# A change to a kernel

A Trainium2 kernel in Tile for eight cores. Each change is traced through the code before it is run; then its result is given, and at the end why.

## The inputs

From the reference program:

~~~python
D_MODEL = 1024
BATCH = 1
SEQ = 1024
DEPTH = 2
MIX_WIDTH = D_MODEL
CONV_CH = MIX_WIDTH // 2
CONV_WIDTH = 31
SG_CH = MIX_WIDTH - CONV_CH
SG_HEADS = 4
SG_HEAD_DIM = SG_CH // SG_HEADS
SG_CHUNK = 128
IN_AB = 2 * CONV_CH + 2 * SG_CH
DIFF_HEAD_DIM = 64
DIFF_HEADS = D_MODEL // (2 * DIFF_HEAD_DIM)
Q_BLOCK = 128
N_BUCKETS = 32
MAX_DISTANCE = 128
D_FF = 4 * D_MODEL
N_EVEN = (DEPTH + 1) // 2
N_ODD = DEPTH // 2
RMS_EPS = 1e-6
LN_EPS = 1e-5
SUBLN_EPS = 1e-5
kernel_name = "hybrid_conv_gmlp_diffattn_adaln_encoder"
_drawn_inputs = setup_float32
def setup_float32(seed: int = 0) -> dict:
    key = jax.random.key(0)
    ks = iter(jax.random.split(key, 40))
    nrm = lambda shape, s: jax.random.normal(next(ks), shape, jnp.float32) * s
    gain = lambda shape: 1.0 + nrm(shape, 0.02)
    D = D_MODEL
    return {
        "x": nrm((BATCH, SEQ, D), 1.0),
        "c": nrm((BATCH, D), 1.0),
        "mix_norm_g": gain((DEPTH, D)),
        "mix_mod_w": nrm((DEPTH, D, 3 * D), 0.5 * D ** -0.5),
        "mix_mod_b": nrm((DEPTH, 3 * D), 0.02),
        "ab_w_in": nrm((N_EVEN, D, IN_AB), D ** -0.5),
        "conv_w": nrm((N_EVEN, CONV_WIDTH, CONV_CH), CONV_WIDTH ** -0.5),
        "conv_b": nrm((N_EVEN, CONV_CH), 0.02),
        "conv_ln_g": gain((N_EVEN, CONV_CH)),
        "conv_ln_b": nrm((N_EVEN, CONV_CH), 0.02),
        "sg_ln_g": gain((N_EVEN, SG_CH)),
        "sg_ln_b": nrm((N_EVEN, SG_CH), 0.02),
        "sg_w": nrm((N_EVEN, SG_HEADS, SG_CHUNK, SG_CHUNK), SG_CHUNK ** -0.5),
        "sg_b": nrm((N_EVEN, SG_HEADS, SG_CHUNK), 0.02),
        "ab_w_out": nrm((N_EVEN, MIX_WIDTH, D), MIX_WIDTH ** -0.5),
        "attn_w_qkv": nrm((N_ODD, D, 3 * D), D ** -0.5),
        "lam_q1": nrm((N_ODD, DIFF_HEAD_DIM), 0.1),
        "lam_k1": nrm((N_ODD, DIFF_HEAD_DIM), 0.1),
        "lam_q2": nrm((N_ODD, DIFF_HEAD_DIM), 0.1),
        "lam_k2": nrm((N_ODD, DIFF_HEAD_DIM), 0.1),
        "subln_g": gain((N_ODD, 2 * DIFF_HEAD_DIM)),
        "attn_w_out": nrm((N_ODD, D, D), D ** -0.5),
        "rel_bias_table": nrm((N_BUCKETS, DIFF_HEADS), 0.2),
        "mlp_norm_g": gain((DEPTH, D)),
        "mlp_mod_w": nrm((DEPTH, D, 3 * D), 0.5 * D ** -0.5),
        "mlp_mod_b": nrm((DEPTH, 3 * D), 0.02),
        "mlp_w1": nrm((DEPTH, D, D_FF), D ** -0.5),
        "mlp_w2": nrm((DEPTH, D_FF, D), D_FF ** -0.5),
        "final_norm_g": gain((D,)),
    }
def setup_float32(seed=0):
    import zlib
    import numpy as np
    out = dict(_drawn_inputs(seed))
    spreads = {}
    factors = {'mix_norm_g': 8.0,
     'conv_b': 64.0,
     'conv_ln_g': 64.0,
     'conv_ln_b': 64.0,
     'sg_ln_g': 8.0,
     'sg_ln_b': 8.0,
     'sg_b': 8.0,
     'lam_q1': 3.654,
     'lam_q2': 5.672,
     'lam_k2': 4.53,
     'subln_g': 64.0,
     'rel_bias_table': 28.517,
     'mlp_norm_g': 4.735,
     'final_norm_g': 7.55}
    for name, (base, spread) in spreads.items():
        noise = np.random.default_rng([zlib.crc32(name.encode()), seed]).standard_normal(out[name].shape)
        drawn = base * np.exp(spread * noise) if base else spread * noise
        out[name] = __import__('jax').numpy.asarray(drawn.astype(out[name].dtype))
    for name, factor in factors.items():
        out[name] = (out[name] * factor).astype(out[name].dtype)
    return out
def setup_inputs():
    return {k: jnp.asarray(v).astype(jnp.bfloat16) for k, v in setup_float32(0).items()}
~~~

## The kernel

This version passes the check below. Parts that the changes do not touch are left out, as marked.

~~~python
import math
import ml_dtypes
import numpy as np
import concourse.bass as bass
from concourse import mybir
from concourse.replica_groups import get_hbm_peer
G = [list(range(8))]
BF = mybir.dt.bfloat16
F16 = mybir.dt.float16
F32 = mybir.dt.float32
ALU = mybir.AluOpType
AF = mybir.ActivationFunctionType
# ... lines 13 to 35 left out
def kernel(tc, ins, outs):
    nc = tc.nc
    out = outs[0]
    pid = nc.partition_id()
    prev_id = (pid + 7) % 8
    next_id = (pid + 1) % 8
    ident_d = nc.inline_tensor(np.eye(128).astype(ml_dtypes.bfloat16), name="c_ident")
    onehot_d = nc.inline_tensor(bucket_onehot(), name="c_onehot")
    mask_d = nc.inline_tensor(halo_mask(), name="c_halomask")
    def pair_exchange(dst, src, _n=[0]):
        _n[0] += 1
        with tc.collective(replica_groups=G, shared_outs=[dst], sems=1, stream=f"px{_n[0]}") as cc:
            (recv,) = cc.sems
            n = 0
            for arm in tc.SwitchCoreId([mybir.EngineType.Pool], n=128):
                peer = get_hbm_peer(arm.pa)
                n = bin(peer.peer_dma_mask).count("1")
                cc.remote_dma(
                    dst, src, remote_sem=recv, pid=peer.peer_pid,
# ... lines 55 to 57 left out
    def allgather(dst, src, pattern="R p f -> S p R f"):
        with tc.collective(replica_groups=G, shared_outs=[dst], sems=1) as cc:
            (recv,) = cc.sems
            inc = cc.remote_dma_broadcast_einops(dst, src, remote_sem=recv, repeat=pattern)
            cc.wait_inc(recv, inc, acquire=[dst])
    with tc.sbuf_pool(name="main", bufs=1) as pool, tc.sbuf_pool(name="wk", bufs=2) as wk, \
# ... lines 64 to 101 stand in the diff
            for c in (1, 0):
                t[c] = chunk(f"{key}{c}", 4, 1024)
# ... lines 104 to 176 stand in the diff
            for m in range(8):
                t = wk.tile([128, 128], F32, name="ht", tag="ht", bufs=3)
                nc.vector.scalar_tensor_tensor(t[:], xt[:, m, :], gs[s][:, m:m + 1], r[:], op0=ALU.mult, op1=ALU.mult)
                if m % 2 == 0:
                    nc.scalar.activation(dst[:, m, :], t[:], AF.Identity, bias=sh[s][:, m:m + 1])
                else:
                    nc.vector.tensor_scalar_add(dst[:, m, :], t[:], sh[s][:, m:m + 1])
        def load_mlp(l):
            w1, w2 = [], []
            w1v = ins["mlp_w1"][l].rearrange("(k p) n -> p k n", p=128)
            w2v = ins["mlp_w2"][l].rearrange("(f p) n -> p f n", p=128)
            for c in range(4):
                w1.append(chunk(f"w1_{l}_{c}", 8, 512))
                nc.sync.dma_start(out=w1[c][:], in_=w1v[:, :, c * 512:(c + 1) * 512])
            for c in range(4):
# ... lines 192 to 198 stand in the diff
            pair_exchange(hP[:], hO[:])
            hidO = mp_.tile([128, 16, 128], BF, name=f"hidO{l}")
            hidP = mp_.tile([128, 16, 128], BF, name=f"hidP{l}")
            def up(h, hid, g):
                p = ps.tile([128, 4, 128], F32, name="up", tag="b1")
                for i in range(4):
                    for k in range(8):
                        nc.tensor.matmul(p[:, i, :], w1[g][:, k, i * 128:(i + 1) * 128], h[:, k, :],
                                         start=(k == 0), stop=(k == 7))
                t = mp_.tile([128, 4, 128], F16, name="rl", tag="rl", bufs=2)
                nc.scalar.activation(t[:], p[:], AF.Relu)
                nc.vector.tensor_tensor(hid[:, g * 4:(g + 1) * 4, :], t[:], t[:], op=ALU.mult)
            for g in (0, 1):
                up(hO, hidO, g)
            for g in range(4):
# ... lines 214 to 219 stand in the diff
                p = ps.tile([128, 4, 128], F32, name="dnp", tag="b1")
                for i in range(4):
                    m = g * 4 + i
                    for f in range(16):
                        nc.tensor.matmul(p[:, i, :], w2[f // 4][:, f % 4, m * 128:(m + 1) * 128], hidP[:, f, :],
                                         start=(f == 0), stop=(f == 15))
                nc.scalar.activation(ys[:, g * 4:(g + 1) * 4, :], p[:], AF.Copy)
            pair_exchange(yr[:], ys[:])
            ss2 = ps.tile([128, 128], F32, name="ss", tag="ss", bufs=1)
            for m in range(8):
                p = ps.tile([128, 128], F32, name="dno", tag="b1")
                for f in range(16):
                    nc.tensor.matmul(p[:], w2[f // 4][:, f % 4, m * 128:(m + 1) * 128], hidO[:, f, :],
                                     start=(f == 0), stop=(f == 15))
                t = mp_.tile([128, 128], F32, name="yt", tag="yt", bufs=8)
                nc.vector.scalar_tensor_tensor(t[:], yr[:, m, :], gate[s][:, m:m + 1], xt[:, m, :],
                                               op0=ALU.mult, op1=ALU.add)
                nc.vector.scalar_tensor_tensor(xnew[:, m, :], p[:], gate[s][:, m:m + 1], t[:],
                                               op0=ALU.mult, op1=ALU.add)
# ... lines 239 to 322 stand in the diff
            st = mx.tile([128, 8], F32, name="st")
# ... lines 324 to 335 stand in the diff
            nc.vector.tensor_tensor(vn[:], vn[:], sglg[:], op=ALU.mult)
            nc.vector.tensor_tensor(vn[:], vn[:], sglb[:], op=ALU.add)
# ... lines 338 to 344 stand in the diff
            uu = mx.tile([128, 4, 128], F32, name="uu")
            nc.vector.scalar_tensor_tensor(uu[:], eu[:], 1.0, pu[:], op0=ALU.add, op1=ALU.mult)
            psg = ps.tile([128, 4, 128], F32, name="psg", tag="b1")
            for g in range(4):
# ... lines 349 to 370 stand in the diff
            for b in range(4):
                s_ = mx.tile([128, 128], F32, name="sgm", bufs=2)
                nc.scalar.activation(s_[:], pcT[:, b, :], AF.Sigmoid, scale=vecT[:, 40 + b:41 + b], bias=vecT[:, 44 + b:45 + b])
                l_ = mx.tile([128, 128], F32, name="lin", bufs=2)
# ... lines 375 to 396 stand in the diff
                for i, k in enumerate((4, 5, 6, 7, 0, 1, 2, 3)):
                    nc.tensor.matmul(py[:], w_out[k // 4][:, k % 4, m * 128:(m + 1) * 128], catT[:, k, :],
                                     start=(i == 0), stop=(i == 7))
                nc.vector.scalar_tensor_tensor(xT1[:, m, :], py[:], gate[0][:, m:m + 1], xT[:, m, :],
# ... lines 401 to 417 stand in the diff
        with tc.collective(replica_groups=G, shared_outs=[big[:]], sems=4) as cc:
            for c in range(4):
                inc = cc.remote_dma_broadcast_einops(
                    big[:, :, 2 * c:2 * c + 2, :], hA[:, 2 * c:2 * c + 2, :], remote_sem=cc.sems[c],
                    repeat="R p k f -> S p R k f")
                cc.wait_inc(cc.sems[c], inc, acquire=[big[:, :, 2 * c:2 * c + 2, :]])
        with tc.sbuf_pool(name="at", bufs=1, reuse_waits="tile") as at:
            qT = at.tile([128, 8, 128], F16, name="qT")
            kT = at.tile([128, 8, 128], F16, name="kT")
            vv = at.tile([128, 8, 128], BF, name="vv")
            nlam = at.tile([128, 1], F32, name="nlam")
            with tc.psum_pool(name="psB", bufs=8) as ps:
# ... lines 430 to 446 left out
                for hh in range(2):
                    pv2 = ps.tile([128, 4, 128], F32, name="pv2", tag="b1")
                    for i in range(4):
                        for k in range(8):
                            nc.tensor.matmul(pv2[:, i, :], big[:, hh * 4 + i, k, :], wq[:, k, 2, :],
                                             start=(k == 0), stop=(k == 7))
                    nc.scalar.activation(vv[:, hh * 4:(hh + 1) * 4, :], pv2[:], AF.Copy)
            oT = at.tile([128, 8, 128], BF, name="oT")
# ... lines 455 to 461 stand in the diff
                    for j in range(2):
                        S = ps.tile([128, 1024], F32, name="S", tag="S", bufs=2)
# ... lines 464 to 499 stand in the diff
                inc = cc.remote_dma_broadcast_einops(oall[:], oT[:], remote_sem=recv, rearrange="R P S F -> S P R F")
                cc.wait_inc(recv, inc, acquire=[oall[:]])
        xT3 = pool.tile([128, 8, 128], F32, name="xT3", tag="xB")
        with tc.psum_pool(name="psD", bufs=7) as ps, tc.sbuf_pool(name="mlp1", bufs=1, reuse_waits="tile") as mp_:
            ss3 = ps.tile([128, 128], F32, name="ss", tag="ss", bufs=1)
            for m in range(8):
                py = ps.tile([128, 128], F32, name="py", tag="b1")
# ... lines 507 to 526 left out
        for h in range(2):
            eng = nc.sync if h == 0 else nc.scalar
            eng.dma_start(out=out[0].rearrange("(r p) f -> p r f", p=128)[:, h * 4:(h + 1) * 4, :], in_=fin[:, h * 4:(h + 1) * 4, :])
~~~

## The check

Each version is built for the chip and then run in the instruction-level simulator with its race detector on. The run must end, and the outputs must be finite and agree with the reference within bounds. A version can fail by a data race, a semaphore race, a deadlock, NaN or inf, wrong values, a read of memory that it has not written, or a refusal by the build. The simulator fills memory that was never written with NaN and refuses most reads of bytes that still belong to an earlier tile. Tile gives a tile its slot at its first write; tiles of one tag take their slots in the order in which the code first writes them, while other ready work may be reordered; a deadlock over slots is found when the kernel is built.

## Change 1, to the kernel above

~~~diff
--- before.py
+++ after.py
@@ -64,38 +64,53 @@
             tc.tile_pool(name="dr", bufs=1, space=bass.MemoryType.DRAM) as dpool:
         mx_guard = tc.sbuf_pool(name="mx", bufs=1)
         mx = mx_guard.__enter__()
-        x_own = mx.tile([128, 1024], BF, name="x_own")
-        nc.sync.dma_start(out=x_own[:], in_=ins["x"][0, bass.ds(pid * 128, 128), :])
+        def after(inst, other):
+            tc.add_manual_dep(inst.ins, other.ins.name, mybir.DependencyInfo(
+                mybir.DependencyClass.Sync, mybir.DependencyReason.DATA), reason="load order")
         cT = pool.tile([128, 8], BF, name="cT")
         nc.scalar.dma_start(out=cT[:], in_=ins["c"][0, :].rearrange("(p k) -> p k", k=8))
         ident = pool.tile([128, 128], BF, name="ident")
         nc.scalar.dma_start(out=ident[:], in_=ident_d[:])
-        ident16 = pool.tile([128, 128], F16, name="ident16")
-        nc.gpsimd.tensor_copy(ident16[:], ident[:])
         modw = {}
         modbr = {}
         def load_mod(s, key, l):
             t = wk.tile([128, 8, 384], BF, name="modw", tag="modw", bufs=2)
-            nc.sync.dma_start(out=t[:], in_=ins[key + "_mod_w"][l].rearrange("(p k) n -> p k n", k=8))
+            i = nc.sync.dma_start(out=t[:], in_=ins[key + "_mod_w"][l].rearrange("(p k) n -> p k n", k=8))
             modw[s] = t
+            return i
         load_mod(0, "mix", 0)
+        modb_t = {}
+        for key in ("mix", "mlp"):
+            t = pool.tile([1, 768], BF, name=f"modb_{key}")
+            nc.scalar.dma_start(out=t[:], in_=ins[key + "_mod_b"].rearrange("(o l) n -> o (l n)", o=1))
+            modb_t[key] = t
         for s, (key, l) in enumerate([("mix", 0), ("mlp", 0), ("mix", 1), ("mlp", 1)]):
-            t = pool.tile([1, 384], BF, name=f"modb{s}")
-            nc.scalar.dma_start(out=t[:], in_=ins[key + "_mod_b"][l:l + 1, :])
-            modbr[s] = t
-        x_halo = mx.tile([30, 1024], BF, name="x_halo")
-        nc.sync.dma_start(out=x_halo[0:15, :], in_=ins["x"][0, bass.ds(prev_id * 128 + 113, 15), :])
-        nc.sync.dma_start(out=x_halo[15:30, :], in_=ins["x"][0, bass.ds(next_id * 128, 15), :])
-        mask = pool.tile([128, 2], F32, name="mask")
-        nc.sync.dma_start(out=mask[:], in_=mask_d[bass.ds(pid, 1), :, :].rearrange("o p t -> p (o t)"))
+            modbr[s] = modb_t[key][:, l * 384:(l + 1) * 384]
+        convw = mx.tile([124, 128], BF, name="convw")
+        nc.scalar.dma_start(out=convw[:], in_=ins["conv_w"][0].rearrange("t (b c) -> (t b) c", c=128))
+        x_own = mx.tile([128, 1024], BF, name="x_own")
+        nc.sync.dma_start(out=x_own[:], in_=ins["x"][0, bass.ds(pid * 128, 128), :])
+        vecA = mx.tile([16, 128], BF, name="vecA")
+        nc.sync.dma_start(out=vecA[:], in_=ins["mix_norm_g"].rearrange("l (k p) -> (l k) p", p=128))
+        x_halo = mx.tile([48, 1024], BF, name="x_halo")
+        nc.vector.memset(x_halo[:], 0.0)
+        nc.sync.dma_start(out=x_halo[0:16, :], in_=ins["x"][0, bass.ds(prev_id * 128 + 112, 16), :])
+        nc.sync.dma_start(out=x_halo[32:48, :], in_=ins["x"][0, bass.ds(next_id * 128, 16), :])
         def chunk(name, a, b):
             return wk.tile([128, a, b], BF, name=name, tag="wb", bufs=12)
         w_in = {}
         w_in_v = ins["ab_w_in"][0].rearrange("(k p) n -> p k n", p=128)
-        for c in (0, 1, 3, 2):
+        def load_in(c):
             w_in[c] = chunk(f"w_in{c}", 8, 512)
-            nc.sync.dma_start(out=w_in[c][:], in_=w_in_v[:, :, c * 512:(c + 1) * 512])
-        load_mod(1, "mlp", 0)
+            return nc.sync.dma_start(out=w_in[c][:], in_=w_in_v[:, :, c * 512:(c + 1) * 512])
+        load_in(0)
+        mask = pool.tile([128, 2], F32, name="mask")
+        nc.sync.dma_start(out=mask[:], in_=mask_d[bass.ds(pid, 1), :, :].rearrange("o p t -> p (o t)"))
+        convb = mx.tile([1, 512], BF, name="convb")
+        nc.sync.dma_start(out=convb[:], in_=ins["conv_b"][:, :])
+        sgb = mx.tile([1, 512], BF, name="sgb")
+        nc.sync.dma_start(out=sgb[:], in_=ins["sg_b"].rearrange("l g p -> l (g p)"))
+        load_in(1)
         def load_out(key):
             v = ins[key][0].rearrange("(k p) n -> p k n", p=128)
             t = {}
@@ -104,73 +119,63 @@
                 nc.sync.dma_start(out=t[c][:], in_=v[:, c * 4:c * 4 + 4, :])
             return t
         diag = [chunk(f"diag{b}", 31, 128) for b in range(4)]
-        w_out = load_out("ab_w_out")
-        convw = mx.tile([124, 128], BF, name="convw")
-        nc.scalar.dma_start(out=convw[:], in_=ins["conv_w"][0].rearrange("t (b c) -> (t b) c", c=128))
-        vecs = mx.tile([49, 128], BF, name="vecs")
-        nc.scalar.dma_start(out=vecs[0:16, :], in_=ins["mix_norm_g"].rearrange("l (k p) -> (l k) p", p=128))
-        nc.scalar.dma_start(out=vecs[16:32, :], in_=ins["mlp_norm_g"].rearrange("l (k p) -> (l k) p", p=128))
-        nc.scalar.dma_start(out=vecs[32:40, :], in_=ins["final_norm_g"].rearrange("(k p) -> k p", p=128))
-        nc.scalar.dma_start(out=vecs[40:44, :], in_=ins["conv_ln_g"].rearrange("l (k p) -> (l k) p", p=128))
-        nc.scalar.dma_start(out=vecs[44:48, :], in_=ins["conv_ln_b"].rearrange("l (k p) -> (l k) p", p=128))
-        nc.scalar.dma_start(out=vecs[48:49, :], in_=ins["subln_g"][:, :])
-        convb = mx.tile([1, 512], BF, name="convb")
-        nc.scalar.dma_start(out=convb[:], in_=ins["conv_b"][:, :])
-        sgb = mx.tile([1, 512], BF, name="sgb")
-        nc.scalar.dma_start(out=sgb[:], in_=ins["sg_b"].rearrange("l g p -> l (g p)"))
-        sgw = mx.tile([128, 4, 128], BF, name="sgw")
-        nc.scalar.dma_start(out=sgw[:], in_=ins["sg_w"][0].rearrange("g p q -> p g q"))
-        sglg = mx.tile([128, 512], BF, name="sglg")
-        nc.scalar.dma_start(out=sglg[:], in_=ins["sg_ln_g"][0:1, :].to_broadcast([128, 512]))
-        sglb = mx.tile([128, 512], BF, name="sglb")
-        nc.scalar.dma_start(out=sglb[:], in_=ins["sg_ln_b"][0:1, :].to_broadcast([128, 512]))
-        lamv = pool.tile([128, 4, 64], BF, name="lamv")
-        for i, nm in enumerate(["lam_q1", "lam_k1", "lam_q2", "lam_k2"]):
-            nc.scalar.dma_start(out=lamv[:, i, :], in_=ins[nm][0:1, :].to_broadcast([128, 64]))
-        tabc = pool.tile([32, 1], BF, name="tabc")
-        nc.scalar.dma_start(out=tabc[:], in_=ins["rel_bias_table"][:, :])
-        onehot = mx.tile([32, 2048], BF, name="onehot")
-        nc.scalar.dma_start(out=onehot[:], in_=onehot_d[:])
         ones = pool.tile([128, 128], BF, name="ones")
         nc.vector.memset(ones[:], 1.0)
         eps6 = pool.tile([128, 1], F32, name="eps6")
         nc.vector.memset(eps6[:], 1e-6)
         mhalf = pool.tile([128, 1], F32, name="mhalf")
         nc.vector.memset(mhalf[:], -0.5)
+        ident16 = pool.tile([128, 128], F16, name="ident16")
+        nc.vector.tensor_copy(ident16[:], ident[:])
+        dummy = pool.tile([1, 2], F32, name="dummy")
+        def preload(func):
+            nc.scalar.activation(dummy[:, 1:2], eps6[0:1, :], func)
         gs = {}
         sh = {}
         gate = {}
         xT = pool.tile([128, 8, 128], F32, name="xT0", tag="xA")
         vecT = pool.tile([128, 49], F32, name="vecT")
-        def compute_mod(s, ps):
-            mp = ps.tile([128, 3], F32, name="mp", tag="b1")
-            for j in range(3):
-                for k in range(8):
-                    nc.tensor.matmul(mp[:, j:j + 1], modw[s][:, k, j * 128:(j + 1) * 128], cact[:, k:k + 1],
-                                     start=(k == 0), stop=False)
-                nc.tensor.matmul(mp[:, j:j + 1], modbr[s][:, j * 128:(j + 1) * 128], ones[0:1, 0:1],
-                                 start=False, stop=True)
-            mine = pool.tile([128, 3], F32, name=f"mine{s}")
+        mod_ev = {}
+        def compute_mods(ss, ps):
+            n = len(ss)
+            mp = ps.tile([128, 3 * n], F32, name="mp", tag="b1")
+            for q, s in enumerate(ss):
+                for j in range(3):
+                    o = mp[:, 3 * q + j:3 * q + j + 1]
+                    for k in range(8):
+                        nc.tensor.matmul(o, modw[s][:, k, j * 128:(j + 1) * 128], cact[:, k:k + 1],
+                                         start=(k == 0), stop=False)
+                    nc.tensor.matmul(o, modbr[s][:, j * 128:(j + 1) * 128], ones[0:1, 0:1],
+                                     start=False, stop=True)
+            mine = pool.tile([128, 3 * n], F32, name=f"mine{ss[0]}")
             nc.vector.tensor_copy(mine[:], mp[:])
-            ev = pool.tile([128, 8, 3], F32, name=f"mod{s}")
+            ev = pool.tile([128, 8, 3 * n], F32, name=f"mod{ss[0]}")
             allgather(ev[:], mine[:])
-            flat = ev[:].rearrange("p r j -> p (r j)")
+            for q, s in enumerate(ss):
+                mod_ev[s] = (ev, q, n)
+        def finish_mod(s):
+            ev, q, n = mod_ev[s]
+            if n == 1:
+                flat = ev[:].rearrange("p r j -> p (r j)")
+            else:
+                t = pool.tile([128, 24], F32, name=f"modf{s}")
+                nc.vector.tensor_copy(t[:].rearrange("p (r j) -> p r j", j=3), ev[:, :, 3 * q:3 * q + 3])
+                flat = t[:]
             sh[s] = flat[:, 0:8]
             gate[s] = flat[:, 16:24]
             goff = {0: 0, 1: 16, 2: 8, 3: 24}[s]
             g = pool.tile([128, 8], F32, name=f"gs{s}")
-            nc.vector.scalar_tensor_tensor(g[:], flat[:, 8:16], 1.0, vecT[:, goff:goff + 8],
-                                           op0=ALU.add, op1=ALU.mult)
+            i = nc.vector.scalar_tensor_tensor(g[:], flat[:, 8:16], 1.0, vecT[:, goff:goff + 8],
+                                               op0=ALU.add, op1=ALU.mult)
             gs[s] = g
+            return i
         def square_sum(ss, xt, m):
             sq = wk.tile([128, 128], BF, name="sq", tag="sq", bufs=3)
             nc.scalar.activation(sq[:], xt[:, m, :], AF.Square)
             nc.tensor.matmul(ss[:], ones[:], sq[:], start=(m == 0), stop=(m == 7))
         def rstd_from(ss):
-            lnv = wk.tile([128, 128], F32, name="lnv", tag="lnv", bufs=1)
-            nc.scalar.activation(lnv[:], ss[:], AF.Ln, bias=eps6[:], scale=1.0 / 1024)
             r = wk.tile([128, 128], F32, name="rT", tag="rT", bufs=1)
-            nc.scalar.activation(r[:], lnv[:], AF.Exp, scale=-0.5)
+            nc.scalar.activation(r[:], ss[:], AF.Abs_reciprocal_sqrt, bias=eps6[:], scale=1.0 / 1024)
             return r
         def modulate_T(dst, xt, ss, s):
             r = rstd_from(ss)
@@ -192,7 +197,7 @@
                 w2.append(chunk(f"w2_{l}_{c}", 4, 1024))
                 nc.sync.dma_start(out=w2[c][:], in_=w2v[:, c * 4:(c + 1) * 4, :])
             return w1, w2
-        def mlp(mp_, ps, l, s, xt, ss, w1, w2, xnew):
+        def mlp(mp_, ps, l, s, xt, ss, w1, w2, xnew, middle=None):
             hO = mp_.tile([128, 8, 128], F16, name=f"hO{l}")
             hP = pool.tile([128, 8, 128], F16, name=f"hP{l}", tag="hP")
             modulate_T(hO, xt, ss, s)
@@ -214,6 +219,8 @@
                 up(hP, hidP, g)
             for g in (2, 3):
                 up(hO, hidO, g)
+            if middle is not None:
+                middle()
             ys = mp_.tile([128, 8, 128], BF if l else F16, name=f"ys{l}")
             yr = pool.tile([128, 8, 128], BF if l else F16, name=f"yr{l}", tag="yr")
             for g in range(2):
@@ -239,84 +246,140 @@
                 square_sum(ss2, xnew, m)
             return ss2
         with tc.psum_pool(name="psA", bufs=7) as ps:
+            preload(AF.Sigmoid)
             sig_c = pool.tile([128, 8], F32, name="sig_c")
             nc.scalar.activation(sig_c[:], cT[:], AF.Sigmoid)
             cact = pool.tile([128, 8], F16, name="cact")
             nc.vector.tensor_tensor(cact[:], cT[:], sig_c[:], op=ALU.mult)
-            vp = ps.tile([128, 49], BF, name="vp", tag="b1")
-            nc.tensor.transpose(vp[:], vecs[:], ident[0:49, 0:49])
-            nc.vector.tensor_copy(vecT[:], vp[:])
-            compute_mod(0, ps)
+            cwp = ps.tile([128, 124], BF, name="cwp", tag="b1")
+            nc.tensor.transpose(cwp[:], convw[:], ident[0:124, 0:124])
+            cwT = mx.tile([128, 124], F32, name="cwT")
+            nc.vector.tensor_copy(cwT[:], cwp[:])
+            def build_diag(eng, b, lo, hi):
+                for t in range(lo, hi):
+                    i = t * 4 + b
+                    if eng is nc.scalar:
+                        nc.scalar.activation(diag[b][:, t, :], ident[:], AF.Copy, scale=cwT[:, i:i + 1])
+                    else:
+                        eng.tensor_scalar_mul(diag[b][:, t, :], ident[:], cwT[:, i:i + 1])
+            build_diag(nc.vector, 0, 0, 10)
+            vp = ps.tile([128, 16], BF, name="vp", tag="b1")
+            nc.tensor.transpose(vp[:], vecA[:], ident[0:16, 0:16])
+            nc.vector.tensor_copy(vecT[:, 0:16], vp[:])
+            compute_mods([0], ps)
             def row_rstd(dst, ss, n, eps, rows):
                 nc.vector.tensor_scalar(dst, ss, 1.0 / n, eps, op0=ALU.mult, op1=ALU.add)
                 nc.gpsimd.tensor_tensor(dst, dst, mhalf[0:rows, :], op=ALU.pow)
             junk = mx.tile([128, 1024], BF, name="junk")
             ssx = mx.tile([128, 1], F32, name="ssx")
             nc.scalar.activation(junk[:], x_own[:], AF.Square, accum_out=ssx[:])
-            ssh = mx.tile([30, 1], F32, name="ssh")
-            junkh = mx.tile([30, 1024], BF, name="junkh")
+            ssh = mx.tile([48, 1], F32, name="ssh")
+            junkh = mx.tile([48, 1024], BF, name="junkh")
             nc.scalar.activation(junkh[:], x_halo[:], AF.Square, accum_out=ssh[:])
             rx = mx.tile([128, 1], F32, name="rx")
             row_rstd(rx[:], ssx[:], 1024, 1e-6, 128)
-            rh = mx.tile([30, 1], F32, name="rh")
-            row_rstd(rh[:], ssh[:], 1024, 1e-6, 30)
+            rh = mx.tile([48, 1], F32, name="rh")
+            row_rstd(rh[:], ssh[:], 1024, 1e-6, 48)
             xr = mx.tile([128, 1024], F16, name="xr")
             nc.vector.tensor_scalar_mul(xr[:], x_own[:], rx[:])
-            xrh = mx.tile([30, 1024], F16, name="xrh")
+            xrh = mx.tile([48, 1024], F16, name="xrh")
             nc.vector.tensor_scalar_mul(xrh[:], x_halo[:], rh[:])
-            pT = ps.tile([128, 8, 128], F16, name="pT", tag="b1")
-            for m in range(8):
-                nc.tensor.transpose(pT[:, m, :], xr[:, m * 128:(m + 1) * 128], ident16[:])
-            pH = ps.tile([128, 8, 30], F16, name="pH", tag="b1")
-            for m in range(8):
-                nc.tensor.transpose(pH[:, m, :], xrh[:, m * 128:(m + 1) * 128], ident16[0:30, 0:30])
-            pX = ps.tile([128, 8, 128], BF, name="pX", tag="b1")
-            for m in range(8):
-                nc.tensor.transpose(pX[:, m, :], x_own[:, m * 128:(m + 1) * 128], ident[:])
-            nc.scalar.activation(xT[:], pX[:], AF.Copy)
-            cwp = ps.tile([128, 124], BF, name="cwp", tag="b1")
-            nc.tensor.transpose(cwp[:], convw[:], ident[0:124, 0:124])
-            cwT = mx.tile([128, 124], F32, name="cwT")
-            nc.vector.tensor_copy(cwT[:], cwp[:])
+            pT = []
+            for hh in range(2):
+                pt = ps.tile([128, 4, 160], F16, name="pT", tag="b1")
+                for i in range(4):
+                    m = hh * 4 + i
+                    c = slice(m * 128, (m + 1) * 128)
+                    nc.tensor.transpose(pt[:, i, 0:16], xrh[0:16, c], ident16[0:16, 0:16])
+                    nc.tensor.transpose(pt[:, i, 16:144], xr[:, c], ident16[:])
+                    nc.tensor.transpose(pt[:, i, 144:160], xrh[32:48, c], ident16[32:48, 32:48])
+                pT.append(pt)
+            gate_inst = finish_mod(0)
+            after(load_in(3), gate_inst)
+            sgw = mx.tile([128, 4, 128], BF, name="sgw")
+            nc.sync.dma_start(out=sgw[:], in_=ins["sg_w"][0].rearrange("g p q -> p g q"))
+            vecB = mx.tile([33, 128], BF, name="vecB")
+            nc.sync.dma_start(out=vecB[0:16, :], in_=ins["mlp_norm_g"].rearrange("l (k p) -> (l k) p", p=128))
+            nc.sync.dma_start(out=vecB[16:24, :], in_=ins["final_norm_g"].rearrange("(k p) -> k p", p=128))
+            nc.sync.dma_start(out=vecB[24:28, :], in_=ins["conv_ln_g"].rearrange("l (k p) -> (l k) p", p=128))
+            nc.sync.dma_start(out=vecB[28:32, :], in_=ins["conv_ln_b"].rearrange("l (k p) -> (l k) p", p=128))
+            nc.sync.dma_start(out=vecB[32:33, :], in_=ins["subln_g"][:, :])
+            sglg = mx.tile([128, 512], BF, name="sglg")
+            nc.sync.dma_start(out=sglg[:], in_=ins["sg_ln_g"][0:1, :].to_broadcast([128, 512]))
+            sglb = mx.tile([128, 512], BF, name="sglb")
+            nc.sync.dma_start(out=sglb[:], in_=ins["sg_ln_b"][0:1, :].to_broadcast([128, 512]))
+            load_in(2)
+            load_mod(1, "mlp", 0)
+            w_out = load_out("ab_w_out")
+            hT = mx.tile([128, 8, 160], F16, name="hT")
+            for m in range(8):
+                if m % 2 == 0:
+                    nc.vector.tensor_scalar(hT[:, m, :], pT[m // 4][:, m % 4, :], gs[0][:, m:m + 1], sh[0][:, m:m + 1],
+                                            op0=ALU.mult, op1=ALU.add)
+                else:
+                    nc.scalar.activation(hT[:, m, :], pT[m // 4][:, m % 4, :], AF.Identity,
+                                         scale=gs[0][:, m:m + 1], bias=sh[0][:, m:m + 1])
+            build_diag(nc.gpsimd, 3, 0, 31)
+            build_diag(nc.vector, 0, 10, 31)
+            build_diag(nc.vector, 1, 0, 31)
+            build_diag(nc.scalar, 2, 0, 25)
+            build_diag(nc.vector, 2, 25, 31)
+            aT = mx.tile([128, 4, 160], F16, name="aT")
+            pvs = []
+            for b in range(4):
+                pv = ps.tile([128, 160], F32, name="pv", tag="b1")
+                for k in range(8):
+                    nc.tensor.matmul(pv[:], w_in[0][:, k, b * 128:(b + 1) * 128], hT[:, k, :],
+                                     start=(k == 0), stop=(k == 7))
+                pvs.append(pv)
+            for b in range(4):
+                pg = ps.tile([128, 160], F32, name="pg", tag="b1")
+                for k in range(8):
+                    nc.tensor.matmul(pg[:], w_in[1][:, k, b * 128:(b + 1) * 128], hT[:, k, :],
+                                     start=(k == 0), stop=(k == 7))
+                sg_ = mx.tile([128, 160], F32, name="sigg", bufs=2)
+                nc.scalar.activation(sg_[:], pg[:], AF.Sigmoid)
+                nc.vector.tensor_tensor(aT[:, b, :], pvs[b][:], sg_[:], op=ALU.mult)
+                nc.vector.tensor_scalar_mul(aT[:, b, 0:16], aT[:, b, 0:16], mask[:, 0:1])
+                nc.vector.tensor_scalar_mul(aT[:, b, 144:160], aT[:, b, 144:160], mask[:, 1:2])
+            pc = ps.tile([128, 512], F32, name="pc", tag="b1")
+            for b in range(4):
+                nc.tensor.matmul(pc[:, b * 128:(b + 1) * 128], ones[0:1, :], convb[:, b * 128:(b + 1) * 128],
+                                 start=True, stop=False)
+                for t in range(31):
+                    nc.tensor.matmul(pc[:, b * 128:(b + 1) * 128], aT[:, b, t + 1:t + 129], diag[b][:, t, :],
+                                     start=False, stop=(t == 30))
+            sc = mx.tile([128, 8], F32, name="sc")
+            cv = mx.tile([128, 512], F32, name="cv")
+            nc.scalar.activation(cv[:], pc[:], AF.Identity, accum_out=sc[:, 0:1])
+            junk3 = mx.tile([128, 512], F32, name="junk3")
+            nc.vector.tensor_tensor_reduce(out=junk3[:], in0=cv[:], in1=cv[:], scale=1.0, scalar=0.0,
+                                           op0=ALU.mult, op1=ALU.add, accum_out=sc[:, 1:2])
+            def row_ln(sum_ap, sq_ap, mu, r, tmp, n, eps):
+                nc.vector.tensor_scalar_mul(mu, sum_ap, 1.0 / n)
+                nc.vector.tensor_tensor(tmp, mu, mu, op=ALU.mult)
+                nc.vector.scalar_tensor_tensor(r, sq_ap, 1.0 / n, tmp, op0=ALU.mult, op1=ALU.subtract)
+                nc.vector.tensor_scalar(r, r, 0.0, eps, op0=ALU.max, op1=ALU.add)
+                nc.gpsimd.tensor_tensor(r, r, mhalf[:], op=ALU.pow)
+            row_ln(sc[:, 0:1], sc[:, 1:2], sc[:, 2:3], sc[:, 3:4], sc[:, 4:5], 512, 1e-5)
+            cn = mx.tile([128, 512], F16, name="cn")
+            nc.vector.tensor_scalar(cn[:], cv[:], sc[:, 2:3], sc[:, 3:4], op0=ALU.subtract, op1=ALU.mult)
             sgp = ps.tile([128, 4, 128], BF, name="sgp", tag="b1")
             for g in range(4):
                 nc.tensor.transpose(sgp[:, g, :], sgw[:, g, :], ident[:])
             sgwT = mx.tile([128, 4, 128], BF, name="sgwT")
             nc.scalar.activation(sgwT[:], sgp[:], AF.Copy)
-            hT = mx.tile([128, 8, 158], F16, name="hT")
-            for m in range(8):
-                nc.vector.tensor_scalar(hT[:, m, 15:143], pT[:, m, :], gs[0][:, m:m + 1], sh[0][:, m:m + 1],
-                                        op0=ALU.mult, op1=ALU.add)
-                nc.scalar.activation(hT[:, m, 0:15], pH[:, m, 0:15], AF.Identity,
-                                     scale=gs[0][:, m:m + 1], bias=sh[0][:, m:m + 1])
-                nc.scalar.activation(hT[:, m, 143:158], pH[:, m, 15:30], AF.Identity,
-                                     scale=gs[0][:, m:m + 1], bias=sh[0][:, m:m + 1])
-            nc.vector.tensor_scalar_mul(hT[:, :, 0:15], hT[:, :, 0:15], mask[:, 0:1])
-            nc.vector.tensor_scalar_mul(hT[:, :, 143:158], hT[:, :, 143:158], mask[:, 1:2])
-            for b in range(4):
-                for t in range(31):
-                    i = t * 4 + b
-                    if t % 4 == 3:
-                        nc.scalar.activation(diag[b][:, t, :], ident[:], AF.Copy, scale=cwT[:, i:i + 1])
-                    else:
-                        nc.vector.tensor_scalar_mul(diag[b][:, t, :], ident[:], cwT[:, i:i + 1])
-            aT = mx.tile([128, 4, 158], F16, name="aT")
-            for b in range(4):
-                pv = ps.tile([128, 158], F32, name="pv", tag="b1")
-                for k in range(8):
-                    nc.tensor.matmul(pv[:], w_in[0][:, k, b * 128:(b + 1) * 128], hT[:, k, :],
-                                     start=(k == 0), stop=(k == 7))
-                pg = ps.tile([128, 158], F32, name="pg", tag="b1")
-                for k in range(8):
-                    nc.tensor.matmul(pg[:], w_in[1][:, k, b * 128:(b + 1) * 128], hT[:, k, :],
-                                     start=(k == 0), stop=(k == 7))
-                sg_ = mx.tile([128, 158], F32, name="sigg", bufs=2)
-                nc.scalar.activation(sg_[:], pg[:], AF.Sigmoid)
-                nc.vector.tensor_tensor(aT[:, b, :], pv[:], sg_[:], op=ALU.mult)
+            vpB = ps.tile([128, 33], BF, name="vpB", tag="b1")
+            nc.tensor.transpose(vpB[:], vecB[:], ident[0:33, 0:33])
+            nc.vector.tensor_copy(vecT[:, 16:49], vpB[:])
+            pX = ps.tile([128, 8, 128], BF, name="pX", tag="b1")
+            for m in range(8):
+                nc.tensor.transpose(pX[:, m, :], x_own[:, m * 128:(m + 1) * 128], ident[:])
+            nc.scalar.activation(xT[:], pX[:], AF.Copy)
             catT = mx.tile([128, 8, 128], F16, name="catT")
             pz = ps.tile([128, 512], F32, name="pz", tag="b1")
             for k in range(8):
-                nc.tensor.matmul(pz[:], hT[:, k, 15:143], w_in[3][:, k, :], start=(k == 0), stop=(k == 7))
+                nc.tensor.matmul(pz[:], hT[:, k, 16:144], w_in[3][:, k, :], start=(k == 0), stop=(k == 7))
             ev = mx.tile([128, 512], F32, name="erfv")
             nc.scalar.activation(ev[:], pz[:], AF.Erf, scale=math.sqrt(0.5))
             wv = mx.tile([128, 512], F32, name="wv")
@@ -324,12 +387,6 @@
             nc.vector.scalar_tensor_tensor(wv[:], ev[:], 1.0, pz[:], op0=ALU.add, op1=ALU.mult, accum_out=st[:, 0:1])
             junk2 = mx.tile([128, 512], BF, name="junk2")
             nc.scalar.activation(junk2[:], wv[:], AF.Square, accum_out=st[:, 1:2])
-            def row_ln(sum_ap, sq_ap, mu, r, tmp, n, eps):
-                nc.vector.tensor_scalar_mul(mu, sum_ap, 1.0 / n)
-                nc.vector.tensor_tensor(tmp, mu, mu, op=ALU.mult)
-                nc.vector.scalar_tensor_tensor(r, sq_ap, 1.0 / n, tmp, op0=ALU.mult, op1=ALU.subtract)
-                nc.vector.tensor_scalar(r, r, 0.0, eps, op0=ALU.max, op1=ALU.add)
-                nc.gpsimd.tensor_tensor(r, r, mhalf[:], op=ALU.pow)
             row_ln(st[:, 0:1], st[:, 1:2], st[:, 2:3], st[:, 3:4], st[:, 4:5], 512, 4e-5)
             vn = mx.tile([128, 512], F16, name="vn")
             nc.vector.tensor_scalar(vn[:], wv[:], st[:, 2:3], st[:, 3:4], op0=ALU.subtract, op1=ALU.mult)
@@ -338,7 +395,7 @@
             pu = ps.tile([128, 4, 128], F32, name="pu", tag="b1")
             for b in range(4):
                 for k in range(8):
-                    nc.tensor.matmul(pu[:, b, :], w_in[2][:, k, b * 128:(b + 1) * 128], hT[:, k, 15:143],
+                    nc.tensor.matmul(pu[:, b, :], w_in[2][:, k, b * 128:(b + 1) * 128], hT[:, k, 16:144],
                                      start=(k == 0), stop=(k == 7))
             eu = mx.tile([128, 4, 128], F32, name="erfu")
             nc.scalar.activation(eu[:], pu[:], AF.Erf, scale=math.sqrt(0.5))
@@ -349,22 +406,6 @@
                 nc.tensor.matmul(psg[:, g, :], vn[:, g * 128:(g + 1) * 128], sgwT[:, g, :], start=True, stop=False)
                 nc.tensor.matmul(psg[:, g, :], ones[0:1, :], sgb[:, g * 128:(g + 1) * 128], start=False, stop=True)
             nc.vector.scalar_tensor_tensor(catT[:, 4:8, :], uu[:], 0.5, psg[:], op0=ALU.mult, op1=ALU.mult)
-            pc = ps.tile([128, 512], F32, name="pc", tag="b1")
-            for b in range(4):
-                nc.tensor.matmul(pc[:, b * 128:(b + 1) * 128], ones[0:1, :], convb[:, b * 128:(b + 1) * 128],
-                                 start=True, stop=False)
-                for t in range(31):
-                    nc.tensor.matmul(pc[:, b * 128:(b + 1) * 128], aT[:, b, t:t + 128], diag[b][:, t, :],
-                                     start=False, stop=(t == 30))
-            sc = mx.tile([128, 8], F32, name="sc")
-            cv = mx.tile([128, 512], F32, name="cv")
-            nc.scalar.activation(cv[:], pc[:], AF.Identity, accum_out=sc[:, 0:1])
-            junk3 = mx.tile([128, 512], F32, name="junk3")
-            nc.vector.tensor_tensor_reduce(out=junk3[:], in0=cv[:], in1=cv[:], scale=1.0, scalar=0.0,
-                                           op0=ALU.mult, op1=ALU.add, accum_out=sc[:, 1:2])
-            row_ln(sc[:, 0:1], sc[:, 1:2], sc[:, 2:3], sc[:, 3:4], sc[:, 4:5], 512, 1e-5)
-            cn = mx.tile([128, 512], F16, name="cn")
-            nc.vector.tensor_scalar(cn[:], cv[:], sc[:, 2:3], sc[:, 3:4], op0=ALU.subtract, op1=ALU.mult)
             pcT = ps.tile([128, 4, 128], F16, name="pcT", tag="b1")
             for b in range(4):
                 nc.tensor.transpose(pcT[:, b, :], cn[:, b * 128:(b + 1) * 128], ident16[:])
@@ -375,22 +416,11 @@
                 nc.vector.tensor_scalar(l_[:], pcT[:, b, :], vecT[:, 40 + b:41 + b], vecT[:, 44 + b:45 + b],
                                         op0=ALU.mult, op1=ALU.add)
                 nc.vector.tensor_tensor(catT[:, b, :], s_[:], l_[:], op=ALU.mult)
-            tabb = mx.tile([32, 128], BF, name="tabb")
-            nc.vector.tensor_copy(tabb[:], tabc[:].to_broadcast([32, 128]))
-            biasT = pool.tile([128, 1920], BF, name="biasT")
-            vd = dpool.tile([128 * 2048], BF, name="vd")
-            for c in range(4):
-                pb = ps.tile([128, 512], F32, name="pb", tag="b1")
-                nc.tensor.matmul(pb[:], tabb[:], onehot[:, c * 512:(c + 1) * 512], start=True, stop=True)
-                vrow = mx.tile([128, 512], BF, name="vrow", bufs=2)
-                nc.scalar.activation(vrow[:], pb[:], AF.Copy)
-                nc.scalar.dma_start(out=vd[:].rearrange("(p n) -> p n", n=2048)[:, c * 512:(c + 1) * 512], in_=vrow[:])
-            nc.scalar.dma_start(out=biasT[:], in_=vd[127:127 + 128 * 2047].rearrange("(p n) -> p n", n=2047)[:, 0:1920])
-            compute_mod(1, ps)
+            compute_mods([1], ps)
             w1_0, w2_0 = load_mlp(0)
-            load_mod(2, "mix", 1)
-            load_mod(3, "mlp", 1)
+            preload(AF.Abs_reciprocal_sqrt)
             xT1 = pool.tile([128, 8, 128], F32, name="xT1", tag="xB")
+            finish_mod(1)
             ss1 = ps.tile([128, 128], F32, name="ss", tag="ss", bufs=1)
             for m in range(8):
                 py = ps.tile([128, 128], F32, name="py", tag="b1")
@@ -401,17 +431,40 @@
                                                op0=ALU.mult, op1=ALU.add)
                 square_sum(ss1, xT1, m)
             xT2 = pool.tile([128, 8, 128], F32, name="xT2", tag="xA")
+            load_mod(2, "mix", 1)
+            load_mod(3, "mlp", 1)
+            tabc = pool.tile([32, 1], BF, name="tabc")
+            nc.sync.dma_start(out=tabc[:], in_=ins["rel_bias_table"][:, :])
+            lamv = pool.tile([128, 4, 64], BF, name="lamv")
+            for i, nm in enumerate(["lam_q1", "lam_k1", "lam_q2", "lam_k2"]):
+                nc.sync.dma_start(out=lamv[:, i, :], in_=ins[nm][0:1, :].to_broadcast([128, 64]))
             wq = pool.tile([128, 8, 3, 128], BF, name="wq")
             wqv = ins["attn_w_qkv"][0].rearrange("(k p) n -> p k n", p=128)
             for j in range(3):
                 nc.sync.dma_start(out=wq[:, :, j, :], in_=wqv[:, :, bass.ds(pid * 128 + j * 1024, 128)])
             mx_guard.__exit__(None, None, None)
+            biasT = pool.tile([128, 1920], BF, name="biasT")
             with tc.sbuf_pool(name="mlp0", bufs=1, reuse_waits="tile") as mp_:
-                ss2 = mlp(mp_, ps, 0, 1, xT1, ss1, w1_0, w2_0, xT2)
-                compute_mod(2, ps)
-                compute_mod(3, ps)
+                onehot = mp_.tile([32, 2048], BF, name="onehot")
+                nc.sync.dma_start(out=onehot[:], in_=onehot_d[:])
+                def middle():
+                    compute_mods([2, 3], ps)
+                    finish_mod(2)
+                    finish_mod(3)
+                    tabb = mp_.tile([32, 128], BF, name="tabb")
+                    nc.vector.tensor_copy(tabb[:], tabc[:].to_broadcast([32, 128]))
+                    vd = dpool.tile([128 * 2048], BF, name="vd")
+                    vrow = mp_.tile([128, 2048], BF, name="vrow")
+                    for c in range(4):
+                        pb = ps.tile([128, 512], F32, name="pb", tag="b1")
+                        nc.tensor.matmul(pb[:], tabb[:], onehot[:, c * 512:(c + 1) * 512], start=True, stop=True)
+                        nc.scalar.activation(vrow[:, c * 512:(c + 1) * 512], pb[:], AF.Copy)
+                    nc.gpsimd.dma_start(out=vd[:].rearrange("(p n) -> p n", n=2048), in_=vrow[:])
+                    nc.gpsimd.dma_start(out=biasT[:], in_=vd[127:127 + 128 * 2047].rearrange("(p n) -> p n", n=2047)[:, 0:1920])
+                ss2 = mlp(mp_, ps, 0, 1, xT1, ss1, w1_0, w2_0, xT2, middle)
                 hA = pool.tile([128, 8, 128], F16, name="hA", tag="hA")
                 modulate_T(hA, xT2, ss2, 2)
+                preload(AF.Exp)
         awo = load_out("attn_w_out")
         w1_1, w2_1 = load_mlp(1)
         big = pool.tile([128, 8, 8, 128], F16, name="big", tag="big")
@@ -455,7 +508,9 @@
             gsub = at.tile([128, 1], F32, name="gsub")
             nc.vector.tensor_scalar_mul(gsub[:], vecT[:, 48:49], 1.0 - LAMBDA_INIT)
             with tc.psum_pool(name="psC", bufs=1) as ps:
-                for i in range(8):
+                nc.vector.tensor_scalar(nlam[:], nlam[:], 6.0e4, -6.0e4, op0=ALU.min, op1=ALU.max)
+                live = {}
+                def scores(i):
                     boff = (7 - i) * 128
                     st_ = at.tile([128, 12], F32, name="ast", bufs=3)
                     pexp = []
@@ -464,36 +519,55 @@
                         for hh in range(2):
                             nc.tensor.matmul(S[:, hh * 512:(hh + 1) * 512], qT[64 * j:64 * j + 64, i, :],
                                              kT[64 * j:64 * j + 64, hh * 4:(hh + 1) * 4, :], start=True, stop=True)
-                        L = at.tile([128, 1024], F32, name="L", bufs=2)
-                        nc.vector.tensor_tensor_reduce(out=L[:], in0=S[:], in1=biasT[:, boff:boff + 1024], scale=1.0,
-                                                       scalar=-3.0e38, op0=ALU.add, op1=ALU.max, accum_out=st_[:, j:j + 1])
-                        nc.vector.tensor_scalar_mul(st_[:, 2 + j:3 + j], st_[:, j:j + 1], -1.0)
-                        pj = at.tile([128, 1024], BF, name=f"p{j}", bufs=2)
-                        nc.scalar.activation(pj[:], L[:], AF.Exp, bias=st_[:, 2 + j:3 + j], accum_out=st_[:, 4 + j:5 + j])
+                        L = at.tile([128, 1024], F32, name="L", bufs=3)
+                        nc.vector.tensor_tensor_reduce(out=L[:], in0=S[:], in1=biasT[:, boff:boff + 1024], scale=-1.0,
+                                                       scalar=3.0e38, op0=ALU.add, op1=ALU.min, accum_out=st_[:, j:j + 1])
+                        pj = at.tile([128, 1024], F16, name=f"p{j}", bufs=2)
+                        nc.scalar.activation(pj[:], L[:], AF.Exp, scale=-1.0, bias=st_[:, j:j + 1], accum_out=st_[:, 4 + j:5 + j])
                         pexp.append(pj)
+                    live[i] = (st_, pexp)
+                def weigh(i):
+                    st_, pexp = live[i]
                     nc.vector.reciprocal(st_[:, 6:8], st_[:, 4:6])
-                    nc.vector.scalar_tensor_tensor(st_[:, 8:9], st_[:, 4:5], nlam[:], st_[:, 7:8], op0=ALU.mult, op1=ALU.mult)
-                    pc1 = at.tile([128, 1024], BF, name="pc1", bufs=2)
-                    nc.gpsimd.tensor_scalar_mul(pc1[:], pexp[1][:], st_[:, 8:9])
+                    d0 = at.tile([128, 128], F16, name="d0", bufs=2)
+                    nc.gpsimd.tensor_scalar_mul(d0[:], ident16[:], st_[:, 6:7])
+                    d1 = at.tile([128, 128], F16, name="d1", bufs=2)
+                    nc.gpsimd.tensor_scalar(d1[:], ident16[:], st_[:, 7:8], nlam[:], op0=ALU.mult, op1=ALU.mult)
                     T = ps.tile([128, 8, 128], F32, name="T", tag="T", bufs=1)
                     for b in range(8):
-                        nc.tensor.matmul(T[:, b, :], pexp[0][:, b * 128:(b + 1) * 128], ident[:], start=True, stop=False)
-                        nc.tensor.matmul(T[:, b, :], pc1[:, b * 128:(b + 1) * 128], ident[:], start=False, stop=True)
+                        nc.tensor.matmul(T[:, b, :], pexp[0][:, b * 128:(b + 1) * 128], d0[:], start=True, stop=False)
+                        nc.tensor.matmul(T[:, b, :], pexp[1][:, b * 128:(b + 1) * 128], d1[:], start=False, stop=True)
                     aTt = at.tile([128, 8, 128], BF, name="aTt", bufs=2)
-                    nc.scalar.activation(aTt[:, 0:4, :], T[:, 0:4, :], AF.Copy)
-                    nc.vector.tensor_copy(aTt[:, 4:8, :], T[:, 4:8, :])
+                    nc.scalar.activation(aTt[:, 0:3, :], T[:, 0:3, :], AF.Copy)
+                    nc.vector.tensor_copy(aTt[:, 3:8, :], T[:, 3:8, :])
+                    live[i] = (st_, aTt)
+                def values(i):
+                    st_, aTt = live.pop(i)
                     po = ps.tile([128, 128], F32, name="po", tag="po", bufs=1)
                     for b in range(8):
                         nc.tensor.matmul(po[:], aTt[:, b, :], vv[:, b, :], start=(b == 0), stop=(b == 7))
                     sqj = at.tile([128, 128], F32, name="sqj", bufs=2)
-                    nc.scalar.activation(sqj[:], po[:], AF.Square, scale=st_[:, 6:7], accum_out=st_[:, 9:10])
-                    nc.vector.tensor_scalar(st_[:, 10:11], st_[:, 9:10], 1.0 / 128, 1e-5, op0=ALU.mult, op1=ALU.add)
+                    nc.scalar.activation(sqj[:], po[:], AF.Square, accum_out=st_[:, 9:10])
+                    nc.gpsimd.tensor_scalar(st_[:, 10:11], st_[:, 9:10], 1.0 / 128, 1e-5, op0=ALU.mult, op1=ALU.add)
                     nc.gpsimd.tensor_tensor(st_[:, 11:12], st_[:, 10:11], mhalf[:], op=ALU.pow)
                     ob = at.tile([128, 128], BF, name="ob", bufs=2)
-                    nc.vector.tensor_scalar(ob[:], po[:], st_[:, 6:7], st_[:, 11:12], op0=ALU.mult, op1=ALU.mult)
+                    nc.vector.tensor_scalar(ob[:], po[:], st_[:, 11:12], None, op0=ALU.mult)
+                    live[i] = ob
+                def finish(i):
+                    ob = live.pop(i)
                     pot = ps.tile([128, 128], BF, name="pot", tag="pot", bufs=1)
                     nc.tensor.transpose(pot[:], ob[:], ident[:])
-                    nc.vector.tensor_scalar_mul(oT[:, i, :], pot[:], gsub[:])
+                    nc.scalar.activation(oT[:, i, :], pot[:], AF.Copy, scale=gsub[:])
+                scores(0)
+                for i in range(8):
+                    if i < 7:
+                        scores(i + 1)
+                    weigh(i)
+                    values(i)
+                    if i:
+                        finish(i - 1)
+                finish(7)
+                preload(AF.Abs_reciprocal_sqrt)
             oall = pool.tile([128, 8, 128], BF, name="oall")
             with tc.collective(replica_groups=G, shared_outs=[oall[:]], sems=1) as cc:
                 (recv,) = cc.sems
~~~

### Trace

1. The diff, hunk by hunk.
- Load block: `modb_t` [1,768] ×2, `vecA` [16,128], `x_halo` [48,1024] with a memset and two 16-row loads; new load order.
- Helpers: `dummy`, `preload`, `compute_mods` (`mp` of 3n columns), `finish_mod`, `Abs_reciprocal_sqrt`.
- `mlp`: optional `middle`.
- psA body: `pT` becomes two tiles [128,4,160] F16 on tag b1; `hT`, `aT` have 160 columns; mask moves to `aT`; conv moves earlier; `vecB` [33,128]; diag split over engines; a manual edge.
- Before MLP 0 and in its `middle`: `tabc`, `lamv`, `biasT`, `onehot`, `vrow`, `vd` move; mods 2 and 3 share one gather.
- Attention: negated `L`, F16 `pj`, diagonals `d0`, `d1`, T split at block 3, software pipeline.

2. Halo rows. For pid 0, `prev_id` is 7 and rows 1008 to 1023 are read; for pid 7, `next_id` is 0 and rows 0 to 15. Nothing leaves the 1024 rows. Are partitions 16 to 31 undefined? `nc.vector.memset(x_halo[:], 0.0)` covers them; the rstd there is 1e-6 to the power -0.5 = 1000, times 0 = 0. Finite.

3. Convolution index. Own row j sits at column 16+j. Tap t reads `aT[:, b, t + 1:t + 129]`, which for output j is column j+t+1, own row j+t-15. The old code had column j+t with own rows from 15, the same row. t=0 reads 1:129, t=15 reads 16:144, t=30 reads 31:159 of 160. The mask on `aT[:, b, 0:16]` and `144:160` zeros the product; the old mask zeroed h, and with no projection bias the product was zero as well. Equal.

4. Diagonals. diag0: DVE 0 to 9, then 10 to 30. diag1: DVE 0 to 30. diag2: ACT 0 to 24, DVE 25 to 30. diag3: Pool 0 to 30. All 31 taps are written before `pc`. `ident` and `cwT` are in SBUF, so the Pool operands are legal.

5. The `pT` transposes. Each `pt` is 4*160*2 = 1280 bytes, one bank. Its writers, per i:
`nc.tensor.transpose(pt[:, i, 0:16], xrh[0:16, c], ident16[0:16, 0:16])` contracts partitions 0 to 15, row tile 0;
`nc.tensor.transpose(pt[:, i, 16:144], xr[:, c], ident16[:])` contracts all 128 rows;
`nc.tensor.transpose(pt[:, i, 144:160], xrh[32:48, c], ident16[32:48, 32:48])` contracts partitions 32 to 47, row tile 32.
Are data and identity aligned? Both start at partition 32, a legal row position. Offsets 320i, 320i+32 and 320i+288 bytes are word aligned and the runs are even, so the 2-byte pair rule holds.

6. May these writes overlap in time? Within one i the full-array transpose uses both row groups and separates the two small ones. At the boundary it does not: i=0 ends with row tile 32 into `pt[:, 0, 144:160]`, and i=1 begins with row tile 0 into `pt[:, 1, 0:16]`. The same pair occurs for i=1 to 2 and 2 to 3, and again in the second half. Both outputs cover 128 partitions, hence all four quadrants of one bank. The Trainium skill's PSUM page states that different row tiles cannot access one PSUM bank at the same time, that software must synchronise them, and that this was measured as PSUM_COLLISION in one bank × quadrant. Its TensorE page says tiles on distinct row groups run concurrently, starts about 4 ns apart. Both operands are long ready (`xrh`, `ident16`), so no wait falls between them. Two TensorE instructions get only queue order from Tile, with row tiles the named exception. Nothing printed orders these writes.

7. Did the old code have this pair? Old `pH` used only `xrh` from partition 0 with 30 rows, and `pT` only 128 rows, in separate tiles. The bias rows `ones[0:1, ...]` mixed with K=128 matmuls share row group 0, so they do not form two disjoint row tiles. Scores use row tiles 0 and 64, but j=0 and j=1 write different `S` slots of two banks each. The pairing in step 6 is new.

8. Vectors. `vecB` rows 0:16, 16:24, 24:28, 28:32, 32 land in `vecT` columns 16:32, 32:40, 40:44, 44:48, 48. `goff` 0 and 8 come from `vecA`, 16 and 24 from `vecB`; `finish_mod(1)` follows the copy of `vpB`. Closed.

9. Mods. For s=2,3, `ev` is [128,8,6]; the copy of `3 * q:3 * q + 3` places r*3+j in 24 columns, the old flat layout. The manual edge joins `load_in(3)` and the gate instruction. Neither consumes the other's result, so either direction forms no cycle; the gather's inputs were loaded earlier on the queues.

10. Tag wb, 12 slots. First writes: w_in0, w_in1, diag0, w_in3, w_in2, w_out1, w_out0, diag3, diag1, diag2: 10 slots. w1_0 takes two more; the third waits for a w_in or diag reader, and none of those readers needs a later load. modw has two slots; load 2 waits for mod 0 and load 3 for mod 1, both computed by then. No deadlock.

11. PSUM tag b1, 7 slots. Four `pv` stay live with up to three `pg`; pg3 takes pg0's slot after `sigg` is formed and needs nothing later. psC: S 2*2, T 2, po 1, pot 1 = 8 banks. Closed.

12. T split. ACT reads blocks 0 to 2 (bank 0); DVE reads 3 to 7 (banks 0 and 1). Is this a collision? It is one tensor and two engines, and Tile serialises a same-bank pair of that kind. This one closes.

13. Attention arithmetic. L = -(S+bias), its min is -max, and exp(-L+min) = exp(S+bias-max). T = p0/s0 + nlam*p1/s1, the old result with 1/s0 already applied, so dropping `scale=st_[:, 6:7]` agrees. s is between 1 and 1024, so 1/s is at least 0.00098, normal in F16; `nlam` is clamped below the F16 maximum. `ast` has 3 slots: scores(3) reuses the slot last read in values(0). scores(2) reuses the p0 and p1 slots after weigh(0). Order holds.

14. Bias table. `vrow` receives all four 512-column parts before the `vd` write; the read of `vd` depends on that write through the DRAM tile. `onehot` loads into mlp0 after mx is released. mx lost `onehot`, `tabb` and `vrow`; `at` trades `pc1` 4 KiB for `L` 4 KiB plus 1 KiB of diagonals. The total cannot be formed from the printed lines, but the growth is small.

15. Weighing. The index, slot and arithmetic changes close. `Abs_reciprocal_sqrt` gets positive inputs; the Trainium skill does not say how accurate it is. What stays open is step 6: adjacent transposes from row tiles 32 and 0 into one bank of `pt`, met early on every core. The forecast is a PSUM bank conflict reported as a data race; the doubt is whether the detector models row tiles.

Verdict before the run: it fails with a data race (chance of passing: 40 in 100).

### Result

The version failed with a data race.

~~~text
concourse.bass_interp.WorkerRaceCondition: Worker process crashed during simulation: 2 (exit code 1), 4 (exit code 1), 6 (exit code 1), 7 (exit code 1), 8 (exit code 1)
Worker 2 raised bass_rust.PsumBankConflict: PSUM bank conflict (core 1): PE WRITE(pT_234) and the earlier PE WRITE(pT_234) both use PSUM bank 5, partitions 0-31, and nothing orders them: the earlier instruction is PE instruction #60 and engine PE is only synchronized with PE instructions through #58. PSUM collision: two Tensor Engine matmuls from different row tiles (stationary operands at SBUF partitions 0 and 32, tiling mode 32x128) write the same PSUM bank quadrant (partitions 0-127 and 0-127) without ordering. The PE array runs different row tiles of one tiling mode concurrently; on trn2 t [cut]
Prior Instruction I-235 :  PE Matmult out=[dt.float16@pT_234_set:[[640, 128], [1, 16]]] in=[dt.float16@ident16_152_set:[[128, 16], [1, 16]], dt.float16@xrh_232_set:[[1024, 16], [1, 128]]] start_tensor_calc=True stop_tensor_calc=True is_transpose=True tile_size=(32, 128) tile_position=(0, 0) ldweights=False  layer=timed_kernel
Current Instruction I-237 :  PE Matmult out=[dt.float16@pT_234_set+144:[[640, 128], [1, 16]]] in=[dt.float16@ident16_152_set+4128:[[128, 16], [1, 16]], dt.float16@xrh_232_set+32768:[[1024, 16], [1, 128]]] start_tensor_calc=True stop_tensor_calc=True is_transpose=True tile_size=(32, 128) tile_position=(32, 0) ldweights=False  layer=timed_kernel
Prior Instruction Traceback:
File "kernel.py", line 293, in kernel
nc.tensor.transpose(pt[:, i, 0:16], xrh[0:16, c], ident16[0:16, 0:16])
Current Instruction Traceback:
File "kernel.py", line 295, in kernel
~~~

## Trying a fix

Step 6 found it, but placed the pair at the boundary. The message, cut after "on trn2 t", pairs I-235 (PE #60, row tile 0) with I-237 (row tile 32) inside i=0; the full-array transpose between is no ordering. Both halos must start at partition 0.

~~~diff
--- before.py
+++ after.py
@@ -93,8 +93,7 @@
         vecA = mx.tile([16, 128], BF, name="vecA")
         nc.sync.dma_start(out=vecA[:], in_=ins["mix_norm_g"].rearrange("l (k p) -> (l k) p", p=128))
-        x_halo = mx.tile([48, 1024], BF, name="x_halo")
-        nc.vector.memset(x_halo[:], 0.0)
-        nc.sync.dma_start(out=x_halo[0:16, :], in_=ins["x"][0, bass.ds(prev_id * 128 + 112, 16), :])
-        nc.sync.dma_start(out=x_halo[32:48, :], in_=ins["x"][0, bass.ds(next_id * 128, 16), :])
+        x_halo = mx.tile([16, 2, 1024], BF, name="x_halo")
+        nc.sync.dma_start(out=x_halo[:, 0, :], in_=ins["x"][0, bass.ds(prev_id * 128 + 112, 16), :])
+        nc.sync.dma_start(out=x_halo[:, 1, :], in_=ins["x"][0, bass.ds(next_id * 128, 16), :])
         def chunk(name, a, b):
             return wk.tile([128, a, b], BF, name=name, tag="wb", bufs=12)
@@ -274,15 +273,18 @@
             ssx = mx.tile([128, 1], F32, name="ssx")
             nc.scalar.activation(junk[:], x_own[:], AF.Square, accum_out=ssx[:])
-            ssh = mx.tile([48, 1], F32, name="ssh")
-            junkh = mx.tile([48, 1024], BF, name="junkh")
-            nc.scalar.activation(junkh[:], x_halo[:], AF.Square, accum_out=ssh[:])
+            ssh = mx.tile([16, 2], F32, name="ssh")
+            junkh = mx.tile([16, 1024], BF, name="junkh")
+            for e in range(2):
+                nc.scalar.activation(junkh[:], x_halo[:, e, :], AF.Square, accum_out=ssh[:, e:e + 1])
             rx = mx.tile([128, 1], F32, name="rx")
             row_rstd(rx[:], ssx[:], 1024, 1e-6, 128)
-            rh = mx.tile([48, 1], F32, name="rh")
-            row_rstd(rh[:], ssh[:], 1024, 1e-6, 48)
+            rh = mx.tile([16, 2], F32, name="rh")
+            for e in range(2):
+                row_rstd(rh[:, e:e + 1], ssh[:, e:e + 1], 1024, 1e-6, 16)
             xr = mx.tile([128, 1024], F16, name="xr")
             nc.vector.tensor_scalar_mul(xr[:], x_own[:], rx[:])
-            xrh = mx.tile([48, 1024], F16, name="xrh")
-            nc.vector.tensor_scalar_mul(xrh[:], x_halo[:], rh[:])
+            xrh = mx.tile([16, 2, 1024], F16, name="xrh")
+            for e in range(2):
+                nc.vector.tensor_scalar_mul(xrh[:, e, :], x_halo[:, e, :], rh[:, e:e + 1])
             pT = []
             for hh in range(2):
@@ -291,7 +293,7 @@
                     m = hh * 4 + i
                     c = slice(m * 128, (m + 1) * 128)
-                    nc.tensor.transpose(pt[:, i, 0:16], xrh[0:16, c], ident16[0:16, 0:16])
+                    nc.tensor.transpose(pt[:, i, 0:16], xrh[:, 0, c], ident16[0:16, 0:16])
                     nc.tensor.transpose(pt[:, i, 16:144], xr[:, c], ident16[:])
-                    nc.tensor.transpose(pt[:, i, 144:160], xrh[32:48, c], ident16[32:48, 32:48])
+                    nc.tensor.transpose(pt[:, i, 144:160], xrh[:, 1, c], ident16[0:16, 0:16])
                 pT.append(pt)
             gate_inst = finish_mod(0)
~~~

Every halo transpose now uses row tile 0, so the two small writes to a bank no longer come from different row tiles; columns and values stay. All 32 halo rows are loaded, so the memset goes. `x_halo` and `xrh` grow by 2 KiB each per partition, less than the 4 KiB of `onehot` plus `vrow` that left mx. The crash came early, so a later fault in the gathers, attention or accuracy may still show. Chance of passing: 75 in 100.

The patched version passed the check.

The run confirms the cure: both halo transposes now take their operands from partition 0, with the F16 `pt` layout and the 160-column evacuation kept. The patched version was not run on a chip. It gives up the single square, rstd and scaling over both halos. "Both halos must start at partition 0" is too strong: a separate PSUM tile for columns 144 to 159 would also keep the two row tiles out of one bank (not run). In mx, `onehot` took 4 KiB and `vrow` 2 KiB, 6 KiB in all, against 4 KiB of growth in the two halo tiles. The small writes number two per trip, so eight per bank.

## Why change 1 failed

The deciding rule, from the message and the PSUM page of the Trainium skill: different row tiles of one tiling mode may not write one bank quadrant without an order, and by the message the full-array transpose queued between them is not one. Before the change the halo operands started at partition 0.

A chip is at risk (not run): that page measured error 1004 for matmul pairs from different row tiles in one bank quadrant at 4 or more fp32 columns; the pair here is of F16 transposes.

The trace in hindsight. The forecast was right, and steps 5 and 6 decided it by row tiles and the shared bank. For the detector, step 6 is false in "separates the two small ones": the reported pair lies within one trip. The boundary pairs were a hazard too, though the message does not name them. The doubt about the detector is settled: it models row tiles. The patched version passed, so the accuracy doubt on `Abs_reciprocal_sqrt` and the open space sum are closed for the check.

To carry over. When small transposes or matmuls take operands from different start partitions such as 0 and 32, list the row tile, PSUM bank and quadrants of each, and do not count a full-array instruction between them as an order.
